# A change to a kernel

A Trainium2 kernel in Tile. Each change is traced through the code before it is run; then its result is given, and at the end why.

## The inputs

From the reference program:

~~~python
D_MODEL = 1024
BATCH = 1
SEQ = 1024
DEPTH = 1
DEC_BATCH = 8
DEC_SEQ = 16
PAST_LEN = 512
CHUNK = 64
EPS = 1e-6
SSD_HEADS = 16
SSD_HEAD_DIM = 64
D_SSM = SSD_HEADS * SSD_HEAD_DIM
SSD_GROUPS = 2
D_STATE = 128
CONV_W = 4
D_CONV = D_SSM + 2 * SSD_GROUPS * D_STATE
FOX_HEADS = 8
FOX_HEAD_DIM = 64
D_FOX = FOX_HEADS * FOX_HEAD_DIM
Q_BLOCK = 128
D_MIX = D_SSM + D_FOX
SPLIT_SIZES = (D_SSM, D_CONV, SSD_HEADS, D_FOX, D_FOX, D_FOX, FOX_HEADS)
D_IN_PROJ = sum(SPLIT_SIZES)
D_FF = 4 * D_MODEL
kernel_name = "hybrid_ssd_fox_streaming_step"
_first_inputs = setup_inputs
_narrow_inputs = setup_inputs
~~~

The reference program's inputs, by name, type and shape:

~~~text
x_prompt: float32 [1, 1024, 1024]
x_sample: float32 [8, 16, 1024]
cache_k: float32 [1, 8, 512, 8, 64]
cache_v: float32 [1, 8, 512, 8, 64]
cache_logf: float32 [1, 8, 512, 8]
state_ssm: float32 [1, 8, 16, 64, 128]
state_conv: float32 [1, 8, 3, 1536]
norm1_w: float32 [1, 1024]
w_in: float32 [1, 1024, 4120]
conv_w: float32 [1, 4, 1536]
conv_b: float32 [1, 1536]
dt_bias: float32 [1, 16]
A_log: float32 [1, 16]
D_skip: float32 [1, 16]
ssd_norm_w: float32 [1, 1024]
f_bias: float32 [1, 8]
q_norm_w: float32 [1, 64]
k_norm_w: float32 [1, 64]
w_out: float32 [1, 1536, 1024]
norm2_w: float32 [1, 1024]
w_up: float32 [1, 1024, 4096]
w_down: float32 [1, 4096, 1024]
~~~

## The kernel

This version passes the check below. Parts that the changes do not touch are left out, as marked.

~~~python
from contextlib import ExitStack, contextmanager
import concourse.bass as bass
import concourse.tile as tile
from concourse import mybir
F32 = mybir.dt.float32
BF16 = mybir.dt.bfloat16
F32R = mybir.dt.float32r
I32 = mybir.dt.int32
AF = mybir.ActivationFunctionType
ALU = mybir.AluOpType
AX = mybir.AxisListType
PSUM = bass.MemoryType.PSUM
DRAM = bass.MemoryType.DRAM
P = 128
D_MODEL = 1024
SEQ = 1024
NB = 8
TS = 16
PAST = 512
T = SEQ + NB * TS
NT = T // P
NTP = SEQ // P
TB = 384
NTB = T // TB
KD = D_MODEL // P
HS = 16
HF = 8
DF = 4096
EPS = 1e-6
NEG = -1e30
NS = 2
MS = 5
NX = 5
MA = 2
MB = 0
FS = 6.0
M1 = 7
GS = 1
GB = 2
MY = 2
SB = 4
XB = 1
NF = DF // 256
TC = T // 4
NC = 2
ORDER = (1, 2, 5, 6, 7, 3, 4)
class Parts:
    def __init__(self, hi, lo):
        self.hi, self.lo = hi, lo
    def __getitem__(self, i):
        part, k = i
        return self.hi[:, k] if part == 0 else self.lo[k // 2][:, k % 2]
class Trunk:
    def __init__(self, nc, tc, I, O):
        self.nc, self.tc, self.I, self.O = nc, tc, I, O
        self.n = 0
    def pool(self, name, bufs=1, side="left", space=None):
        kw = dict(name=name, bufs=bufs, reuse_waits="tile")
        if space is not None:
            kw["space"] = space
        else:
            kw["side"] = side
        g = self.tc.tile_pool(**kw)
        return g
    def t(self, pool, shape, dt, tag, bufs=None):
        self.n += 1
        kw = {} if bufs is None else {"bufs": bufs}
        return pool.tile(shape, dt, tag=tag, name=f"{tag}_{self.n}", **kw)
    def psum(self, tag):
        if tag == "t" and self.turn:
            tag = self.turn[0]
            self.turn = self.turn[::-1]
        return self.t(self.pp[tag], [P, 512], F32, tag)
    @contextmanager
    def later(self, by=1000000):
        self.tc.cur_priority += by
        try:
            yield
        finally:
            self.tc.cur_priority -= by
    def rsqrt(self, pool, v, out, n):
# ... lines 82 to 89 left out
        for it in range(3):
            nc.vector.tensor_tensor(a, y, y, op=ALU.mult)
            nc.vector.tensor_tensor(a, a, xh, op=ALU.mult)
            nc.vector.scalar_tensor_tensor(out if it == 2 else y, a, 1.5, y, op0=ALU.add, op1=ALU.mult)
    def split(self, src, n, raw_pool, pool, tag, bufs, lo="v"):
        nc = self.nc
        raw = self.t(raw_pool, [P, n], F32, "wraw")
        nc.sync.dma_start(raw, src)
        w = self.t(pool, [P, 2, n], F32R, tag, bufs)
        nc.scalar.activation(w[:, 0, :], raw, AF.Copy)
        eng = nc.vector if lo == "v" else nc.gpsimd
        eng.tensor_tensor(w[:, 1, :], raw, w[:, 0, :].bitcast(F32), op=ALU.subtract)
        return w
    def mm(self, out, lhsT, rhs, start, stop):
        self.nc.tensor.matmul(out, lhsT, rhs, start=start, stop=stop)
    def consts(self):
        nc, I = self.nc, self.I
# ... lines 107 to 141 left out
    def params(self):
        nc, I, cp = self.nc, self.I, self.cp
        nc.sync.dma_start(self.bias24, I["bias24"].partition_broadcast(P))
        self.dsk = self.t(cp, [P, 8], F32, "dsk")
        nc.sync.dma_start(self.dsk, I["dsk"])
        self.snw = self.t(cp, [P, 8], F32, "snw")
        nc.sync.dma_start(self.snw, I["snw"])
        nc.vector.tensor_scalar(self.snw, self.snw, 0.5, None, op0=ALU.mult)
        self.w2 = self.t(self.cp0, [P, KD], F32, "w2")
        nc.sync.dma_start(self.w2, I["n2w"])
    def hi_tile(self, tb, dt):
        return self.t(self.xa if tb == 0 else self.xp, [P, KD, TB], dt, f"xh{tb}", 1)
    def lo_tile(self, tb, i, dt):
        return self.t(self.xa if tb == 0 else self.xp, [P, 2, TB], dt, f"xl{tb}{i}", 1)
    def load_x(self, tb, pr):
        nc, I = self.nc, self.I
# ... lines 158 to 197 left out
        nc, I, O, c = self.nc, self.I, self.O, self.c
# ... lines 199 to 298 left out
    def gates(self):
        nc, I, O, c = self.nc, self.I, self.O, self.c
        with self.pool("g1", 1) as p:
            N = NT * 24
# ... lines 303 to 326 left out
    def scans(self):
        nc, I, c = self.nc, self.I, self.c
        cp, dp = self.cp, self.dp
        with self.pool("sc1", 1) as p:
# ... lines 331 to 419 left out
            nc.sync.dma_start(self.nckTd, nT)
    def put_row(self, k, r, src):
        d = {"q1": self.QS, "k1": self.KS}.get(k)
        if d is None:
            d = self.rows[k][:, r, :, :]
        else:
            d = d[:, d.shape[1] - 4 + r, :].rearrange("h (i t) -> h i t", t=P)
        self.nc.sync.dma_start(d.rearrange("h i t -> i h t"), src)
    def product(self, ps, ws, xh):
        for k in range(KD):
            w = ws[k // 4]
            o = (k % 4) * P
            self.mm(ps[:, :TB], w[:, 0, o:o + P], xh[0, k], k == 0, False)
            self.mm(ps[:, :TB], w[:, 0, o:o + P], xh[1, k], False, False)
            self.mm(ps[:, :TB], w[:, 1, o:o + P], xh[0, k], False, k == KD - 1)
    def dense_in(self, order):
        nc, I, O, c = self.nc, self.I, self.O, self.c
        p = self.dtmp
        for cb in order:
# ... lines 439 to 475 left out
            yield 11.7
    def dense_z(self, tbs):
        nc, I = self.nc, self.I
        for cb in range(8):
# ... lines 480 to 491 left out
    def fox_operands(self, g, h, n, p, bufs, x="", big=None):
# ... lines 493 to 495 left out
        for w, src in (("k", self.KS[2 * g + h]), ("q", self.QS[2 * g + h])):
# ... lines 497 to 511 left out
    def fox_max(self):
# ... lines 513 to 523 left out
        for g in range(4):
            for h in range(2):
                r = self.fox_operands(g, h, 1, p, 1)
                for bank in (((0, 0), (2, 0)), ((1, 0), (5, 1)), ((3, 0),), ((4, 0),), ((4, 1), (6, 1)),
# ... lines 528 to 531 left out
                    for i, a in bank:
                        W = (i + 1) * P
# ... lines 534 to 573 left out
    def fox_prompt(self):
# ... lines 575 to 577 left out
        for g in range(4):
# ... lines 579 to 587 left out
            for h in range(2):
                if g == 2 and h == 1:
                    big = self.hi_tile(1, F32R).rearrange("p k t -> p (k t)")
                    big = [big[:, i * SEQ:(i + 1) * SEQ] for i in range(3)]
                    big.append(self.t(self.xp, [P, T], F32R, "r1b", 1)[:, 0:SEQ])
                    ops.append(self.fox_operands(g, h, 2, None, 1, "", big))
                else:
                    s = 1 - h if g == 3 else h
                    ops.append(self.fox_operands(g, h, 2, (self.fxr, self.fx2)[s], 1, str(s)))
            ol = []
            for a in range(2):
                ol.append(self.t(p, [P, 2, 512], F32, "ol", 2))
                for h in range(2):
                    nc.sync.dma_start(ol[a][64 * h:64 * h + 64, 1],
                                      self.lid[2 * g + h, 4 * a:4 * a + 4, :].rearrange("i t -> (i t)").partition_broadcast(64))
            for h in range(2):
                x, y = slice(64 * h, 64 * h + 64), slice(64 - 64 * h, 128 - 64 * h)
                r, v = ops[h], vs[h]
                for a in range(2):
                    o, li = ol[a][:, 0], ol[a][:, 1]
                    po = self.psum("mo"[a])
                    J = 4 * a + 4
                    for j in range(J):
# ... lines 611 to 624 left out
                        if n % 2 == 0:
                            nc.vector.tensor_copy(eh[:, 0, w], ps[:, w])
                        nc.vector.tensor_tensor(eh[:, 1, w], ps[:, w], eh[:, 0, w].bitcast(F32), op=ALU.subtract)
                        q = slice(lo - 512 * a, 512)
                        both = v[:, j].rearrange("p a d -> p (a d)")
# ... lines 630 to 634 left out
                    if h == 1:
                        nc.vector.tensor_tensor(o, o, li, op=ALU.mult)
                        st = self.t(p, [P, 2, 512], F32R, "st", 2)
                        nc.scalar.activation(st[:, 0, :], o, AF.Copy)
                        nc.vector.tensor_tensor(st[:, 1, :], o, st[:, 0, :].bitcast(F32), op=ALU.subtract)
                        if g == 3:
                            self.mo.append(st)
                            continue
                        for tb, t0, f0, n0 in ((0, 0, 0, 384), (1, 0, 384, 128)) if a == 0 else ((1, 128, 0, 256), (2, 0, 256, 256)):
                            nc.scalar.dma_start(self.mFd[g][tb][:, :, t0:t0 + n0], st[:, :, f0:f0 + n0].bitcast(F32))
    def fox_sample(self):
        nc, I, c = self.nc, self.I, self.c
        p = self.fsp
        if True:
# ... lines 649 to 682 left out
            for b in range(NB):
# ... lines 684 to 687 left out
                D = self.t(p, [P, PAST + P], F32, "D")
# ... lines 689 to 727 left out
            for g in range(4):
                st = self.t(p, [P, 2, P], F32R, "st", 2)
                nc.scalar.activation(st[:, 0], oS[:, g], AF.Copy)
                nc.vector.tensor_tensor(st[:, 1], oS[:, g], st[:, 0].bitcast(F32), op=ALU.subtract)
                nc.sync.dma_start(self.mFd[g][2][:, :, TB - P:TB], st.bitcast(F32))
            yield 0.1
    def ssd_load(self, g, ch, sx, nb):
        nc, p = self.nc, self.sp
        acsT = self.acsTd.rearrange("(c h) t -> c h t", h=HS)
        M = self.t(p, [P, 8, P], F32, "M", 3)
        nc.sync.dma_start(M, acsT[ch, 8 * g:8 * g + 8, :].partition_broadcast(P))
        bt = self.t(p, [P, P], F32, "bt", 2)
        nc.sync.dma_start(bt, self.bcD[g][ch])
        ct = self.t(self.sps if sx else p, [P, P], F32, "ct" + sx, nb)
        nc.sync.dma_start(ct, self.bcD[2 + g][ch])
        x = self.t(p, [P, 4, P], F32, "x", 2)
        nc.sync.dma_start(x, self.xD[g][ch].rearrange("b p t -> p b t"))
        return M, bt, ct, x
    def ssd_diag(self, g, ch, sx, nb, st=None):
# ... lines 747 to 749 left out
        E = None
        if smp:
            E = self.t(self.sps, [P, 4, P], F32, "E" + sx, nb)
# ... lines 753 to 755 left out
            nc.scalar.activation(E, E, AF.Exp)
        elif st is not None:
            ch_ = self.t(self.sp2, [P, 8, P], F32, "ch", 2)
            nc.scalar.activation(ch_, M, AF.Exp)
# ... lines 760 to 783 left out
        for j in range(4):
            for e in range(2):
                h = 2 * j + e
                out = pd[64 * e:64 * e + 64, j * P:(j + 1) * P]
                self.mm(out, xd[:, h, :], M[:, h, :], True, st is None)
                if st is not None:
                    self.mm(out, st[:, h * 64:(h + 1) * 64], ch_[:, h, :], False, True)
        y = self.t(self.sps if smp else p, [P, 4, P], F32, "y" + sx, 1 if smp else 2)
# ... lines 792 to 812 left out
    def ssd_sample(self):
        nc, I, O, c, p = self.nc, self.I, self.O, self.c, self.sps
        fl = lambda a: a.rearrange("p a b -> p (a b)")
        for g in range(2):
            y, ct, E, bk, xt = self.ssd_diag(g, NTP, "s", 1)
            D = self.t(self.dp, [NB, 4, TS, 640], F32, f"xbD{g}")
            for n, (src, w, o) in enumerate(((xt, 512, 0), (bk, P, 512))):
                for k, tag in enumerate(("my", "z")):
                    st = fl(self.t(self.mtp, [P, 4, P], F32, tag, 2))[:, 0:w]
                    if k == 0:
                        hi = st
                        nc.scalar.activation(hi.bitcast(F32R), src, AF.Copy)
                    else:
                        nc.gpsimd.tensor_tensor(st.bitcast(F32R), src, hi, op=ALU.subtract)
                    for q in ((k, k + 2), (2 * k, 2 * k + 1))[n]:
                        nc.scalar.dma_start(D[:, q, :, o:o + w], st)
            yield
            for q in range(2):
# ... lines 831 to 842 left out
                for i in range(4):
                    b = 4 * q + i
                    ts = slice(b * TS, (b + 1) * TS)
                    o4 = po.rearrange("p (j x) -> p j x", x=P)[:, :, 32 * i + TS * (i % 2):32 * i + TS * (i % 2) + TS]
                    nc.vector.tensor_tensor(E[:, :, ts], o4, E[:, :, ts], op=ALU.mult)
                ts = slice(q * 64, q * 64 + 64)
                nc.vector.tensor_tensor(y[:, :, ts], y[:, :, ts], E[:, :, ts], op=ALU.add)
                for i in range(4):
                    b = 4 * q + i
                    if b % 2 == 0:
                        S = self.t(p, [P, 640], F32R, "xb", XB)
# ... lines 854 to 881 left out
    def norm_ssd(self, tb, tag):
# ... lines 883 to 892 left out
        for g in range(2):
            rb = self.t(p, [P, TB], F32, f"rb{g}", 1)
            self.bcast_tok(p, rv[:, 3 * g:3 * g + 3], rb, tag, [self.t(p, [P, 4, P], F32R, x, 2)[:, 0:3] for x in ("z", "my")])
            for i in (2 * g, 2 * g + 1):
                ys = []
                for j in range(2):
                    k = 2 * i + j
                    ys.append(self.t(p, [P, 4, P], F32, "z", 2).rearrange("p a b -> p (a b)")[:, 0:TB])
                    nc.vector.scalar_tensor_tensor(ys[j], self.yz[i][:, j], self.snw[:, k:k + 1], rb, op0=ALU.mult, op1=ALU.mult)
                m.lo.append(self.lo_tile(tb, i, F32R))
                for j in range(2):
                    k = 2 * i + j
                    nc.scalar.activation(m[0, k], ys[j], AF.Copy)
                    nc.vector.tensor_tensor(m[1, k], ys[j], m[0, k].bitcast(F32), op=ALU.subtract)
    def out_ssd(self, tb):
        nc = self.nc
        mx = self.ms[tb]
        if tb == 1:
            self.x21, self.x22 = self.hi_tile(0, F32), [self.lo_tile(0, i, F32) for i in range(4)]
            x2 = Parts(self.x21, self.x22)
            self.x2 = [None] + [[x2[part, k] for k in range(KD)] for part in range(2)]
        for m in range(KD):
            xx = self.t(self.dz, [P, TB], F32, "zr", 2) if tb == 0 else self.x2[tb][m]
# ... lines 916 to 928 left out
    def out_fox(self):
# ... lines 930 to 932 left out
        for tb in range(NTB):
            tags = (("ka1", "kb1", "qa1"), ("qb1", "eh", "eh"), ("eh", "eh", "ol", "ol"))[tb]
            mf.append([])
            for k, tag in enumerate(tags):
                f = F32 if tag == "ol" else F32R
                m = self.t(self.fx2 if tag[1:] in ("a1", "b1") else self.fxp, [P, 2, 512], f, tag, {"eh": 4, "ol": 2}.get(tag, 1))
                m = m[:, :, 0:P if k == 3 else TB]
                src = self.mFd[k][tb][:, :, TB - P:TB] if k == 3 else self.mFd[k][tb]
                nc.sync.dma_start(m if tag == "ol" else m.bitcast(F32), src)
                mf[tb].append([(m.bitcast(F32R) if tag == "ol" else m, 0)])
        a, b = self.mo
        mf[0].append([(a[:, :, 0:TB], 0)])
        mf[1].append([(a[:, :, TB:512], 0), (b[:, :, 0:256], 128)])
        mf[2][3].insert(0, (b[:, :, 256:512], 0))
        mf[2][3][1] = (mf[2][3][1][0], 256)
        accs = [self.t(self.mtp, [P, TB], F32, f"rb{tb}", 1) for tb in range(2)]
        self.room = self.t(self.xap, [P, 2, 2 * TC], F32, "XA60")
        self.diag = self.t(self.xap, [P, 3, TB], F32R, "XA50")
        accs.append(self.room[:, 0, 0:TB])
        self.accs = accs
        for tbs in ((0, 1), (2,)):
            for m in range(KD):
                w = self.split(self.I["wof"][m], 512, self.wr, self.wp, "w", 4, "v")
                for tb in tbs:
                    xx, acc = self.x2[tb][m], accs[tb]
                    if tb == 0:
# ... lines 959 to 961 left out
                    for k in range(4):
                        o = k * P
                        for i, (x, t) in enumerate(mf[tb][k]):
                            out = ps[:, t:t + x.shape[2]]
                            self.mm(out, w[:, 0, o:o + P], x[:, 0, :], k == 0, False)
                            self.mm(out, w[:, 0, o:o + P], x[:, 1, :], False, False)
                            self.mm(out, w[:, 1, o:o + P], x[:, 0, :], False, k == 3 and i == len(mf[tb][k]) - 1)
                    with self.later(-1010000):
                        nc.vector.tensor_tensor(xx, ps[:, :TB], xx, op=ALU.add)
                        nc.gpsimd.dma_start(self.x2r[m][:, tb * TB:(tb + 1) * TB], xx)
                        if m == 0:
                            nc.scalar.activation(acc, xx, AF.Square)
                        else:
                            sq = self.t(self.mtp, [P, 4, P], F32, ("z", "my")[n % 2], 2).rearrange("p a b -> p (a b)")[:, 0:TB]
                            nc.scalar.activation(sq, xx, AF.Square)
                            nc.vector.tensor_tensor(acc, acc, sq, op=ALU.add)
            if tbs[0] == 0:
                with self.later(-1010000):
                    rb = self.norm2(tbs)
                self.XA = {i: self.block("A", i) for i in (1, 2, 3, 0)}
                with self.later(-1010000):
                    self.made_a = self.chain("A", ((0, (1, 2)), (1, (0, 3))), rb, self.XA)
                    self.rb = rb
    def norm2(self, tbs):
        nc = self.nc
        N = 3 * len(tbs)
        if N == 6:
            p, ps = self.mtp, self.psum("t")
        else:
            p, banks = self.x2p, self.bank2()
            ps = banks[:, 0]
        for n, tb in enumerate(tbs):
            for j in range(3):
                self.mm(ps[:, 3 * n + j:3 * n + j + 1], self.accs[tb][:, j * P:(j + 1) * P], self.c["ones"][:, 0:1], True, True)
        v = self.t(p, [P, 6], F32, "v", 1)[:, 0:N]
        rv = self.t(p, [P, 6], F32, "rv", 1)[:, 0:N]
        nc.vector.tensor_scalar(v, ps[:, 0:N], 1.0 / D_MODEL, EPS, op0=ALU.mult, op1=ALU.add)
        self.rsqrt(p, v, rv, N)
        rbs = []
        for n, tb in enumerate(tbs):
            if N == 6:
                rb = self.t(p, [P, TB], F32, f"rb{tb}", 1)
                self.bcast_tok(p, rv[:, 3 * n:3 * n + 3], rb, "om"[tb],
                               [self.t(p, [P, 4, P], F32R, x, 2)[:, 0:3] for x in ("z", "my")])
            else:
                rb = self.room[:, 1, 0:TB]
                self.bcast_tok(p, rv, rb, None, [self.diag[:, i].rearrange("p (a b) -> p a b", b=P) for i in range(2)], banks[:, 1])
            if N == 6:
                self.nc.scalar.activation(self.room[:, tb, TB:TB + TB - TC], rb[:, TC:TB], AF.Copy)
            rbs.append(rb)
        return rbs
    def chain(self, part, blocks, rbs, X):
        nc = self.nc
        pin = self.tc.keep_in_program_order
        lo = []
        for tb, ops in blocks:
            for p in range(KD // 2):
                src = self.pieces(part, p // 2, tb % 2)[p % 2]
                for k in (2 * p, 2 * p + 1):
                    x = self.x2[tb][k][:, 0:TC]
                    pin(nc.vector.scalar_tensor_tensor(x, x, self.w2[:, k:k + 1], rbs[tb][:, 0:TC], op0=ALU.mult, op1=ALU.mult))
                t = X[ops[p // 2]][p % 2]
                nc.scalar.activation(t[:, 0], src, AF.Copy)
                lo.append((t, src))
                if len(lo) > 1:
                    self.lo_part(*lo.pop(0))
        return self.lo_part(*lo.pop(0))
    def lo_part(self, t, src):
        return self.tc.keep_in_program_order(
            self.nc.vector.tensor_tensor(t[:, 1], src, t[:, 0].bitcast(F32), op=ALU.subtract))
    def scaled_rest(self, tb, rb):
        for k in range(KD):
            self.nc.vector.scalar_tensor_tensor(self.g3[:, k, (TB - TC) * tb:(TB - TC) * (tb + 1)], self.x2[tb][k][:, TC:TB],
                                                self.w2[:, k:k + 1], rb, op0=ALU.mult, op1=ALU.mult)
    def pieces(self, part, half, c):
        if (part, c) == ("B", 0):
            return [self.x22[2 * half + i][:, :, 0:TC] for i in range(2)]
        x = {("A", 0): self.x20, ("A", 1): self.x21, ("B", 1): self.g3}[part, c]
        return [x[:, 4 * half + 2 * i:4 * half + 2 * i + 2, 0:TC] for i in range(2)]
    def block(self, part, i):
        return [self.place(part, i, j, F32R) for j in range(2)]
    def place(self, part, i, j, dt):
        return self.t(self.xap if part == "A" else self.xbp, [P, 2, 2, TC], dt, f"X{part}{i or 4}{j}")
    def operand(self, part, i, X):
        nc = self.nc
        b11, b12 = self.pieces(part, 0, 0), self.pieces(part, 0, 1)
        b21, b22 = self.pieces(part, 1, 0), self.pieces(part, 1, 1)
        src, minus = {1: (b11, None), 2: (b21, None), 0: (b12, None), 3: (b22, None),
                      5: (b11, (b12, b11)), 6: (b11, (b22, b11)), 7: (b12, (b22, b12)), 4: (b21, (b21, b11))}[i]
        for j in range(2):
            if minus is not None:
                self.tc.keep_in_program_order(nc.vector.tensor_tensor(src[j], minus[0][j], minus[1][j], op=ALU.subtract))
            hi, lo = X[j][:, 0], X[j][:, 1]
            nc.scalar.activation(hi, src[j], AF.Copy)
            nc.vector.tensor_tensor(lo, src[j], hi.bitcast(F32), op=ALU.subtract)
    def bank2(self):
        return self.t(self.pd, [P, 2, 512], F32, "D", 4)
    def raws(self, load, n, raw=None, plain=False):
        a = {}
        for ij, pool, tag in ((0, self.wr, "wraw"), (1, self.wr, "wraw"), (2, self.wr, "wraw"), (3, self.wr, "wraw") if plain else (3, self.wr2, "a22")):
            a[ij] = raw[ij] if raw is not None and ij < 3 else self.t(pool, [P, 512], F32, tag)[:, 0:n]
            nc = self.nc
            nc.sync.dma_start(a[ij], load(ij))
        return a[0], a[1], a[2], a[3]
    def parts(self, src, n, w=None):
        nc = self.nc
        if w is None:
            w = self.t(self.wp, [P, 2, 512], F32R, "w", 4)
        nc.scalar.activation(w[:, 0, 0:n], src, AF.Copy)
        nc.vector.tensor_tensor(w[:, 1, 0:n], src, w[:, 0, 0:n].bitcast(F32), op=ALU.subtract)
        return w
    def weights(self, load, n, raw=None, pin=lambda x: x):
        a11, a12, a21, a22 = self.raws(load, n, raw)
        v = self.nc.vector
        yield 1, self.parts(a11, n)
        yield 2, self.parts(a12, n)
        s1 = self.t(self.wr2, [P, 512], F32, "s1", 1)[:, 0:n]
        pin(v.tensor_tensor(s1, a21, a22, op=ALU.add))
        yield 5, self.parts(s1, n)
        s2 = self.t(self.wr2, [P, 512], F32, "s2", 1)[:, 0:n]
        v.tensor_tensor(s2, s1, a11, op=ALU.subtract)
        yield 6, self.parts(s2, n)
        pin(v.tensor_tensor(a21, a11, a21, op=ALU.subtract))
        yield 7, self.parts(a21, n)
        v.tensor_tensor(a12, a12, s2, op=ALU.subtract)
        yield 3, self.parts(a12, n)
        yield 4, self.parts(a22, n)
    def strassen(self, load, nk, rhs, ev, after=None, raw=None, pre=None, **kw):
        for i, w in self.weights(load, nk * P, raw, **kw):
            if i == 1 and pre is not None:
                pre()
            ps = self.bank2()
            for part in range(2):
                for k in range(nk):
                    hi, lo = rhs(i, part, k)
                    o = slice(k * P, (k + 1) * P)
                    out = ps[:, part, 0:TC]
                    self.mm(out, w[:, 0, o], hi, k == 0, False)
                    self.mm(out, w[:, 0, o], lo, False, False)
                    self.mm(out, w[:, 1, o], hi, False, k == nk - 1)
            ev(i, ps[:, :, 0:TC])
            if after is not None:
                after(i)
    def squared(self, h):
        nc = self.nc
        nc.scalar.activation(h, h, AF.Relu)
        nc.scalar.activation(h, h, AF.Square)
    def hidden_out(self, f, hb, ts, n):
        nc = self.nc
        def put(slot, x):
            go = lambda: nc.gpsimd.dma_start(self.Hd[f][:, slot], x)
            self.late.append(go) if f == NF - 1 else go()
        sub = lambda o, a, b: nc.vector.tensor_tensor(o, a, b, op=ALU.subtract)
        H = lambda b: hb[b]
        if n == 0:
            put(0, H(0))
        elif n == 3:
            put(2, H(3))
        elif n == 1:
            sub(ts[0], H(1), H(0))
            put(3, ts[0])
            sub(ts[1], H(3), ts[0])
            put(4, ts[1])
            sub(ts[2], H(3), H(1))
            put(5, ts[2])
        else:
            put(1, H(2))
            sub(ts[3], H(2), ts[1])
            put(6, ts[3])
    def up_plain(self, f, A, B):
        nc, I = self.nc, self.I
        halves = lambda part, i, dt: [self.place(part, i, j, dt) for j in range(2)]
        hb = [x[:, j] for x in halves("B", (6, 7)[f], F32) for j in range(2)]
        if f:
            ws = [x.rearrange("p a b t -> p (a b t)")[:, 0:1024].rearrange("p (a b) -> p a b", a=2)
                  for x in [self.place("A", i, 1, F32R) for i in (5, 6)] + halves("A", 7, F32R)]
        else:
            ws = [None] * 4
        a = [self.parts(x, 512, w) for x, w in zip(self.raws(lambda ij: I["wu"][f, ij], 512, plain=True), ws)]
        for part, X in enumerate((A, B)):
            if f:
                groups = (((0, 0), (0, 1)), ((1, 0), (1, 1)))
            else:
                groups = (((0, 0), (1, 0)), ((0, 1), (1, 1)))
            for group in groups:
                banks = self.bank2()
                order = [(n, half, j) for half in range(2) for j in range(2) for n in range(2)]
                if f:
                    order.sort()
                for n, half, j in order:
                    row, col = group[n]
                    ps = banks[:, n, 0:TC]
                    w, x = a[2 * row + half], X[((1, 2), (0, 3))[col][half]][j]
                    for k in range(2):
                        o = slice((2 * j + k) * P, (2 * j + k + 1) * P)
                        self.mm(ps, w[:, 0, o], x[:, 0, k], half == j == k == 0, False)
                        self.mm(ps, w[:, 0, o], x[:, 1, k], False, False)
                        self.mm(ps, w[:, 1, o], x[:, 0, k], False, half == j == k == 1)
                    if half == j == 1:
                        h = hb[2 * row + col][:, part]
                        nc.scalar.activation(h, ps, AF.Relu)
                        nc.scalar.activation(h, h, AF.Square)
            yield
        ts = [x[:, j] for x in halves("B", 5, F32) for j in range(2)]
        for n in (0, 3, 1, 2):
            self.hidden_out(f, hb, ts, n)
        yield
    def up(self, f):
        nc, I = self.nc, self.I
        if f % 2 == 0:
            hb = self.t(self.x2p, [P, 4, 2, TB], F32, "x20")[:, :, :, 0:TC]
        else:
            hb = self.t(self.xa, [P, 4, 2, TB], F32, "xh0", 1)[:, :, :, 0:TC]
        ts = [self.lo_tile(0, j, F32)[:, :, 0:TC] for j in range(4)]
        add = lambda o, a, b: nc.vector.tensor_tensor(o, a, b, op=ALU.add)
        h = [hb[:, b] for b in range(4)]
        def done(n):
            self.squared(h[n])
            self.hidden_out(f, h, ts, n)
        def ev(i, ps):
            if i == 1:
                nc.scalar.activation(h[0], ps, AF.Copy)
                nc.scalar.activation(h[1], ps, AF.Copy)
            elif i == 2:
                add(h[0], ps, h[0])
                done(0)
            elif i == 5:
                nc.scalar.activation(h[3], ps, AF.Copy)
# ... lines 1190 to 1193 left out
                add(h[1], h[1], h[3])
                add(h[3], h[3], h[2])
                done(3)
            elif i == 3:
                add(h[1], ps, h[1])
                done(1)
            else:
                add(h[2], ps, h[2])
                done(2)
        def rhs(i, part, k):
            x = (self.XA, self.XB)[part][i][k // 2]
            return x[:, 0, k % 2], x[:, 1, k % 2]
        self.strassen(lambda ij: I["wu"][f, ij], 4, rhs, ev)
    def mlp(self):
        XA, XB = self.XA, {}
        self.XB = XB
        self.late = []
        for i in (1, 2, 0, 3):
            XB[i] = self.block("B", i)
        first, second = (self.up_plain(f, XA, XB) for f in range(2))
        next(first)
        next(second)
        with self.later(-1010000):
            rb, = self.norm2((2,))
            made_b = self.chain("B", ((2, (1, 2)),), {2: rb}, XB)
        for ins, tbs in ((self.made_a, (0, 1)), (made_b, (2,))):
            with self.tc.issue_after(ins.ins):
                for tb in tbs:
                    self.scaled_rest(tb, self.room[:, tb, TB:TB + TB - TC] if tb < 2 else rb[:, TC:TB])
        for i in (0, 3):
            self.operand("B", i, XB[i])
        next(first)
        next(first)
        next(second)
        for i in (5, 6, 4, 7):
            XA[i] = self.block("A", i)
            self.operand("A", i, XA[i])
        next(second)
        for i in (5, 6, 7, 4):
            XB[i] = self.block("B", i)
            self.operand("B", i, XB[i])
        for f in range(NC, NF):
            self.up(f)
    def hidden(self, f, i):
        n = ORDER.index(i)
        n = 2 * n + f % 4 if f % 4 < 2 else 7 * (f % 4) + n
        h = self.hs[f, i] = self.place("AB"[n // 2 % 2], ORDER[n // 4], n % 2, F32R)
        self.nc.gpsimd.dma_start(h[:, 1].bitcast(F32), self.Hd[f][:, (1, 2, 3, 5, 6, 7, 4).index(i)])
    def hidden_parts(self, f, i):
        nc = self.nc
        self.parted.add((f, i))
        h = self.hs[f, i]
        raw = h[:, 1].bitcast(F32)
        nc.scalar.activation(h[:, 0], raw, AF.Copy)
        nc.vector.tensor_tensor(h[:, 1], raw, h[:, 0].bitcast(F32), op=ALU.subtract)
    def yrows(self, q, x):
        y = self.y[q]
        for r in range(2):
            v = x(2 * q + r).rearrange("p (b t) -> p b t", t=TB)
            for c, d, o in ((0, v[:, 0, 0:TC], y[r][0][:, 0]), (0, v[:, 2, 0:TC], y[r][0][:, 1]),
                            (1, v[:, 1, 0:TC], y[r][1][:, 0]),
                            (1, v[:, :, TC:TB], y[r][1][:, 1].rearrange("p (b t) -> p b t", t=TB - TC))):
                yield r, c, d, o
    def load_y(self, q, eng):
        for r, c, d, o in self.yrows(q, lambda m: self.x2r[m]):
            eng.dma_start(o, d)
    def down(self, q, fs, first, last, after, **kw):
        nc, O = self.nc, self.O
        if first and q == 3:
            self.a2[q] = self.t(self.al, [P, 2, TC], F32, "a23")
        y, a2 = self.y[q], self.a2[q]
        raw = None
        if first and q == 0:
            r = self.t(self.al, [P, 2, TC], F32, "a23").rearrange("p a t -> p (a t)")
            raw = [self.t(self.al, [P, 256], F32, "a11"), r[:, 0:256], r[:, 256:512]]
        add = lambda o, a: nc.vector.tensor_tensor(o, a, o, op=ALU.add)
        def both(rc, a):
            if q in self.yw:
                o = self.yw[q]
                add(o[:, :, 1] if rc == "r" else o[:, 1], a.unsqueeze(1).to_broadcast([P, 2, 2, TC]))
            else:
                for j in range(2):
                    add(y[j][1] if rc == "r" else y[1][j], a)
        def out(r0, c0):
            if last:
                for r, c, d, o in self.yrows(q, lambda m: O["yT"][m * P:(m + 1) * P, :]):
                    if (r, c) == (r0, c0):
                        nc.sync.dma_start(d, o)
        def ev(i, ps):
            if i == 1:
                add(y[0][0], ps)
                if first:
                    nc.scalar.activation(a2, ps, AF.Copy)
                else:
                    add(a2, ps)
            elif i == 2:
                add(y[0][0], ps)
                out(0, 0)
            elif i == 5:
                both("r", ps)
            elif i == 6:
                add(a2, ps)
                if last:
                    add(y[0][1], a2)
                    both("c", a2)
            elif i == 7:
                both("c", ps)
                out(1, 1)
            elif i == 3:
                add(y[0][1], ps)
                out(0, 1)
            else:
                add(y[1][0], ps)
                out(1, 0)
        def rhs(i, part, k):
            h = self.hs[fs[k], i]
            assert (fs[k], i) in self.parted, (q, fs, fs[k], i)
            return h[:, 0, part], h[:, 1, part]
        ks = slice(fs[0] * P, (fs[-1] + 1) * P)
        self.strassen(lambda ij: self.I["wd"][q, ij, :, ks], len(fs), rhs, ev, after, raw, **kw)
    def mlp_down(self):
        self.hs = {}
        steps = [(0, 0, 1), (1, 0, 2), (2, 0, 3), (3, 0, 3), (0, 2, 4), (1, 3, 5), (2, 4, 6), (3, 4, 7), (0, 5, 8), (1, 6, 9),
                 (2, 7, 10), (3, 8, 11), (0, 9, 12), (1, 10, 12), (2, 11, 13), (3, 12, 15), (0, 13, 15), (2, 14, 15), (1, 13, 15)]
        end = {f: n for n, (q, a, b) in enumerate(steps) for f in range(a, b + 1)}
        nc = self.nc
        parts = [self.t(self.x2p, [P, KD, TC], F32, "g3")] + [self.t(p, [P, KD * TB], F32, n) for p, n in ((self.x2p, "x20"), (self.xa, "xh0"))]
        parts[1:] = [p.rearrange("p (a t) -> p a t", t=TC)[:, 0:KD + 2] for p in (x[:, 0:(KD + 2) * TC] for x in parts[1:])]
        self.yw = {q: p[:, 0:KD].rearrange("p (r c t) n -> p r c t n", r=2, c=2) for q, p in enumerate(parts)}
        self.y = {q: [[y[:, r, c] for c in range(2)] for r in range(2)] for q, y in self.yw.items()}
        lo = [self.lo_tile(0, j, F32)[:, :, 0:TC] for j in range(4)]
        self.y[3] = [lo[0:2], lo[2:4]]
        self.a2 = {q: self.t(self.al, [P, 2, TC], F32, f"a2{q}") for q in (0,)}
        for q in (1, 2):
            self.a2[q] = parts[q][:, KD:KD + 2]
        self.load_y(0, nc.sync)
        for i in ORDER:
            for f in range(2):
                self.hidden(f, i)
        for put in self.late:
            put()
        for i in ORDER:
            self.hidden(2, i)
        for i in ORDER:
            self.hidden(3, i)
        self.load_y(2, nc.gpsimd)
        self.load_y(3, nc.gpsimd)
        begin = {f: min(n for n, (q, a, b) in enumerate(steps) if a <= f <= b) for f in range(NF)}
        coming = [(f, i) for f in (2, 3) for i in ORDER]
        self.parted = set()
        for i in ORDER:
            for f in range(2):
                self.hidden_parts(f, i)
        wait = []
        for n, (q, a, b) in enumerate(steps):
            def after(i):
                wait.append([])
                for f in range(NF - 4):
                    if end[f] == n:
                        self.hidden(f + 4, i)
                        wait[-1].append((f + 4, i))
                if len(wait) > 4:
                    coming.extend(wait.pop(0))
                coming.sort(key=lambda fi: (begin[fi[0]], ORDER.index(fi[1])))
                for _ in range(2 if len(coming) > 3 else 1):
                    if coming:
                        self.hidden_parts(*coming.pop(0))
            kw = {}
            if n in (1, 2):
                kw["pin"] = self.tc.keep_in_program_order
            if n == 1:
                kw["pre"] = lambda: self.load_y(1, nc.sync)
            self.down(q, list(range(a, b + 1)), n < 4, b == NF - 1, after, **kw)
    def beside(self, a, b, n):
        for _ in a:
            for _ in range(n):
                next(b, None)
            yield
    def weave(self, dense, chain):
        for _ in chain:
            pass
        with self.later():
            for _ in dense:
                pass
    def build(self):
        nc, tc, I, O = self.nc, self.tc, self.I, self.O
        from itertools import chain
        with ExitStack() as es:
            self.cp0 = es.enter_context(self.pool("const0"))
            c1 = ExitStack()
            self.cp = cp = c1.enter_context(self.pool("const1", 1))
            self.dp = dp = es.enter_context(self.tc.tile_pool(name="dram", bufs=1, space=DRAM))
            sb, s3, s12 = ExitStack(), ExitStack(), ExitStack()
            pb = sb.enter_context(self.pool("psb", 2, space=PSUM))
            pt = s3.enter_context(self.pool("pst", 1, space=PSUM))
            self.turn = "tc"
            pc = s12.enter_context(self.pool("psc", 2, space=PSUM))
            self.pp = {"d": pb, "t": pt, "c": pt, "s": pc, "o": pc}
            ld = lambda pl, nm, shape, src: (lambda t: (nc.sync.dma_start(t, src), t)[1])(self.t(pl, shape, F32, nm))
            self.rstd1 = self.t(cp, [P, NT], F32, "rstd1")
            self.dt = self.t(cp, [P, NT, HS], F32, "dt")
# ... lines 1395 to 1406 left out
            self.mFd = [[self.t(dp, [P, 2, TB], F32, f"mFd{g}{tb}") for tb in range(NTB)] for g in range(4)]
            ws, xas, xs = ExitStack(), ExitStack(), ExitStack()
            self.wp = ws.enter_context(self.pool("w", 4, "right"))
            self.wr = ws.enter_context(self.pool("wr", 3, "right"))
            self.xa = xas.enter_context(self.pool("xa", 1, "right"))
            self.xp = xs.enter_context(self.pool("xh", 1, "right"))
            self.r1b = self.t(self.xp, [P, T], F32, "r1b")
            self.cF = self.t(cp, [P, NTP, HF], F32, "cF")
            self.nlc = self.t(cp, [P, NTP, HF], F32, "nlc")
            self.qkTd = self.t(dp, [P, 2, 4, P], F32, "qkTd")
            sc = ExitStack()
            self.c2 = sc.enter_context(self.pool("c2", 1))
            self.lf = self.t(self.c2, [P, NT, HF], F32, "lf")
            self.acs = self.t(self.c2, [P, NT, HS], F32, "acs")
# ... lines 1421 to 1426 left out
            self.turn = ""
            pc = s3.enter_context(self.pool("ps1", 1, space=PSUM))
            self.pp = {"d": pb, "t": pt, "u": pc, "s": pc, "o": pc, "c": pt, "m": pc}
            p3, sps, p4, fx_, fm, fr_ = (ExitStack() for _ in range(6))
            self.dz = p4.enter_context(self.pool("dz", 1, "right"))
            mt = ExitStack()
            self.mtp = mt.enter_context(self.pool("mt", 1))
            self.fmp = fm.enter_context(self.pool("fm", 1, "right"))
            fx = self.fox_max()
            with self.pool("dx", 1, "right") as self.dtmp, self.pool("fs", 2) as self.fsp:
                self.cwh = ld(self.dtmp, "cwh", [P, 12, 4], I["cw"])
                self.cbh = ld(self.dtmp, "cbh", [P, 12], I["cb"])
# ... lines 1439 to 1446 left out
                nc.gpsimd.dma_start(O["sconv_o"], self.scv)
            self.sp = p3.enter_context(self.pool("ssd", 2))
            self.sp2 = p3.enter_context(self.pool("ssc", 2))
            self.sps = sps.enter_context(self.pool("sps", 2))
            self.mtags = "um"
            with self.later():
                self.dense_z((0,))
                self.dense_z((1, 2))
# ... lines 1455 to 1457 left out
            for ch in range(NTP):
                for g in range(2):
                    self.ssd(g, ch, st[g])
                    for _ in range(NS):
                        next(smp, None)
                    if ch == MS and g == 1:
                        for _ in smp:
                            pass
                        sps.close()
                        self.fxs = fr_.enter_context(self.pool("fxs", 1, "right"))
                    for _ in range(NX):
                        next(fx, None)
                if ch == MA:
                    for _ in fx:
                        pass
                    fm.close()
                    self.fxr = fr_.enter_context(self.pool("fxr", 1, "right"))
                if MB <= ch < MB + 3:
                    self.mix_ssd(next(mixes))
                    if ch == MB + 2:
                        self.norm_ssd(0, "m")
            p3.close()
            self.fxp = fx_.enter_context(self.pool("fx", 2))
            self.fx2 = fx_.enter_context(self.pool("fx2", 1))
            fp = self.fox_prompt()
            def some_fox(step):
                while step > 0:
                    u = next(fp, None)
                    if u is None:
                        break
                    step -= u
# ... lines 1489 to 1494 left out
            for _ in fp:
                pass
            with self.later():
                for tb in range(NTB):
                    self.out_ssd(tb)
            fr_.close()
            p4.close()
            xs.close()
            self.x2p = xas.enter_context(self.pool("x2", 1, "right"))
            self.x20 = self.t(self.x2p, [P, KD, TB], F32, "x20")
            self.x2[0] = [self.x20[:, k] for k in range(KD)]
            self.g3 = self.t(self.x2p, [P, KD, TC], F32, "g3")
            xo, xb = ExitStack(), ExitStack()
            self.xap = xo.enter_context(self.pool("XA", 1, "right"))
            with self.later():
                self.out_fox()
            fx_.close()
# ... lines 1512 to 1514 left out
            sb.close()
            self.pd = es.enter_context(self.pool("psD", 4, space=PSUM))
            self.wr2 = es.enter_context(self.pool("wr2", 2))
            self.al = es.enter_context(self.pool("AL", 1))
            self.xbp = xb.enter_context(self.pool("XB", 1))
            with self.later():
                self.mlp()
            with self.later():
                self.mlp_down()
            xb.close()
# ... lines 1525 to 1527 left out
def layout(inp):
    import numpy as np
    g = {k: np.asarray(v) for k, v in inp.items()}
    a = {}
# ... lines 1532 to 1534 left out
    oz, oc, od, oq, ok, ov, of = 0, 1024, 2560, 2576, 3088, 3600, 4112
    gs = []
    for i in range(4):
# ... lines 1538 to 1540 left out
        m = np.concatenate(cols, 1)
        gs.append(m.reshape(KD, P, -1).transpose(1, 0, 2).reshape(P, -1))
    a["wq0"] = gs[0]
    a["wq"] = np.stack(gs[1:])
# ... lines 1545 to 1566 left out
OUTS = {"yT": (D_MODEL, T), "kx": (NT, P, 512), "vx": (NT, P, 512), "lf": (P, NT, HF), "pssm": (P, 1024),
        "sssm": (NB, P, 1024), "pconv": (P, 12, 3), "sconv_o": (P, 12, NB, 3)}
def kernel(**inputs):
    import numpy as np
    import concourse.bacc as _bacc
    from concourse.bass_utils import run_bass_kernel_spmd as _run
    nc = _bacc.Bacc("TRN2", target_bir_lowering=False, num_devices=1)
    arrays = layout(inputs)
    I = {k: nc.dram_tensor("in_" + k, v.shape, mybir.dt.from_np(v.dtype), kind="ExternalInput").ap()
         for k, v in arrays.items()}
    O = {k: nc.dram_tensor("out_" + k, s, F32, kind="ExternalOutput").ap() for k, s in OUTS.items()}
    with tile.TileContext(nc, schedule_with_timeline_sim=True) as tc:
        Trunk(nc, tc, I, O).build()
    res = _run(nc, [{"in_" + k: v for k, v in arrays.items()}], core_ids=[0]).results[0]
# ... lines 1581 to 1596 left out
~~~

## The check

Each version is built for the chip and then run in the instruction-level simulator with its race detector on. The run must end, and the outputs must be finite and agree with the reference within bounds. A version can fail by a data race, a semaphore race, a deadlock, NaN or inf, wrong values, a read of memory that it has not written, or a refusal by the build. The simulator fills memory that was never written with NaN and refuses most reads of bytes that still belong to an earlier tile. Tile gives a tile its slot at its first write; tiles of one tag take their slots in the order in which the code first writes them, while other ready work may be reordered; a deadlock over slots is found when the kernel is built.

## Change 1, to the kernel above

~~~diff
--- before.py
+++ after.py
@@ -1041,6 +1041,8 @@
     def block(self, part, i):
         return [self.place(part, i, j, F32R) for j in range(2)]
     def place(self, part, i, j, dt):
+        if part == "A" and i in (5, 6):
+            i, j = 5 + j, i - 5
         return self.t(self.xap if part == "A" else self.xbp, [P, 2, 2, TC], dt, f"X{part}{i or 4}{j}")
     def operand(self, part, i, X):
         nc = self.nc
@@ -1050,7 +1052,8 @@
                       5: (b11, (b12, b11)), 6: (b11, (b22, b11)), 7: (b12, (b22, b12)), 4: (b21, (b21, b11))}[i]
         for j in range(2):
             if minus is not None:
-                self.tc.keep_in_program_order(nc.vector.tensor_tensor(src[j], minus[0][j], minus[1][j], op=ALU.subtract))
+                with self.tc.issue_after(self.made_b.ins):
+                    nc.vector.tensor_tensor(src[j], minus[0][j], minus[1][j], op=ALU.subtract)
             hi, lo = X[j][:, 0], X[j][:, 1]
             nc.scalar.activation(hi, src[j], AF.Copy)
             nc.vector.tensor_tensor(lo, src[j], hi.bitcast(F32), op=ALU.subtract)
@@ -1070,18 +1073,21 @@
         nc.scalar.activation(w[:, 0, 0:n], src, AF.Copy)
         nc.vector.tensor_tensor(w[:, 1, 0:n], src, w[:, 0, 0:n].bitcast(F32), op=ALU.subtract)
         return w
-    def weights(self, load, n, raw=None, pin=lambda x: x):
+    def weights(self, load, n, raw=None, behind=None):
         a11, a12, a21, a22 = self.raws(load, n, raw)
         v = self.nc.vector
         yield 1, self.parts(a11, n)
         yield 2, self.parts(a12, n)
         s1 = self.t(self.wr2, [P, 512], F32, "s1", 1)[:, 0:n]
-        pin(v.tensor_tensor(s1, a21, a22, op=ALU.add))
+        with ExitStack() as es:
+            if behind is not None:
+                es.enter_context(self.tc.issue_after(behind))
+            v.tensor_tensor(s1, a21, a22, op=ALU.add)
         yield 5, self.parts(s1, n)
         s2 = self.t(self.wr2, [P, 512], F32, "s2", 1)[:, 0:n]
         v.tensor_tensor(s2, s1, a11, op=ALU.subtract)
         yield 6, self.parts(s2, n)
-        pin(v.tensor_tensor(a21, a11, a21, op=ALU.subtract))
+        v.tensor_tensor(a21, a11, a21, op=ALU.subtract)
         yield 7, self.parts(a21, n)
         v.tensor_tensor(a12, a12, s2, op=ALU.subtract)
         yield 3, self.parts(a12, n)
@@ -1134,7 +1140,7 @@
         hb = [x[:, j] for x in halves("B", (6, 7)[f], F32) for j in range(2)]
         if f:
             ws = [x.rearrange("p a b t -> p (a b t)")[:, 0:1024].rearrange("p (a b) -> p a b", a=2)
-                  for x in [self.place("A", i, 1, F32R) for i in (5, 6)] + halves("A", 7, F32R)]
+                  for x in halves("A", 6, F32R) + halves("A", 7, F32R)]
         else:
             ws = [None] * 4
         a = [self.parts(x, 512, w) for x, w in zip(self.raws(lambda ij: I["wu"][f, ij], 512, plain=True), ws)]
@@ -1162,7 +1168,7 @@
                         nc.scalar.activation(h, ps, AF.Relu)
                         nc.scalar.activation(h, h, AF.Square)
             yield
-        ts = [x[:, j] for x in halves("B", 5, F32) for j in range(2)]
+        ts = [x[:, j] for x in halves("B", 5 + f, F32) for j in range(2)]
         for n in (0, 3, 1, 2):
             self.hidden_out(f, hb, ts, n)
         yield
@@ -1215,8 +1221,8 @@
         next(second)
         with self.later(-1010000):
             rb, = self.norm2((2,))
-            made_b = self.chain("B", ((2, (1, 2)),), {2: rb}, XB)
-        for ins, tbs in ((self.made_a, (0, 1)), (made_b, (2,))):
+            self.made_b = self.chain("B", ((2, (1, 2)),), {2: rb}, XB)
+        for ins, tbs in ((self.made_a, (0, 1)), (self.made_b, (2,))):
             with self.tc.issue_after(ins.ins):
                 for tb in tbs:
                     self.scaled_rest(tb, self.room[:, tb, TB:TB + TB - TC] if tb < 2 else rb[:, TC:TB])
@@ -1245,7 +1251,7 @@
         h = self.hs[f, i]
         raw = h[:, 1].bitcast(F32)
         nc.scalar.activation(h[:, 0], raw, AF.Copy)
-        nc.vector.tensor_tensor(h[:, 1], raw, h[:, 0].bitcast(F32), op=ALU.subtract)
+        self.h_lo.append(nc.vector.tensor_tensor(h[:, 1], raw, h[:, 0].bitcast(F32), op=ALU.subtract))
     def yrows(self, q, x):
         y = self.y[q]
         for r in range(2):
@@ -1312,7 +1318,7 @@
         ks = slice(fs[0] * P, (fs[-1] + 1) * P)
         self.strassen(lambda ij: self.I["wd"][q, ij, :, ks], len(fs), rhs, ev, after, raw, **kw)
     def mlp_down(self):
-        self.hs = {}
+        self.hs, self.h_lo = {}, []
         steps = [(0, 0, 1), (1, 0, 2), (2, 0, 3), (3, 0, 3), (0, 2, 4), (1, 3, 5), (2, 4, 6), (3, 4, 7), (0, 5, 8), (1, 6, 9),
                  (2, 7, 10), (3, 8, 11), (0, 9, 12), (1, 10, 12), (2, 11, 13), (3, 12, 15), (0, 13, 15), (2, 14, 15), (1, 13, 15)]
         end = {f: n for n, (q, a, b) in enumerate(steps) for f in range(a, b + 1)}
@@ -1359,9 +1365,8 @@
                     if coming:
                         self.hidden_parts(*coming.pop(0))
             kw = {}
-            if n in (1, 2):
-                kw["pin"] = self.tc.keep_in_program_order
             if n == 1:
+                kw["behind"] = self.h_lo[2 * len(ORDER) - 1].ins
                 kw["pre"] = lambda: self.load_y(1, nc.sync)
             self.down(q, list(range(a, b + 1)), n < 4, b == NF - 1, after, **kw)
     def beside(self, a, b, n):
~~~

### Trace

1. The hunks in order.
 - `place`: for part "A" and i in (5, 6), remaps (i, j) to (5 + j, i - 5). It touches tags XA50, XA51, XA60 and XA61.
 - `operand`: the in-place subtraction loses `keep_in_program_order` and gains `issue_after(self.made_b.ins)`.
 - `weights`: parameter `pin` becomes `behind`. The s1 add may sit in an `issue_after`, and the a21 subtraction is unpinned.
 - `up_plain`: `ws` for f = 1 becomes `halves("A", 6)` plus `halves("A", 7)`; `ts` becomes B tag 5 + f.
 - `mlp`: `made_b` becomes an attribute.
 - `hidden_parts`: appends the subtraction to `h_lo`, which `mlp_down` creates empty.
 - `mlp_down`: kw for n == 1 gains `behind`; the pin for n in (1, 2) goes.

2. `place`, worked by hand. The tuple assignment evaluates its right side first. (5,0) gives 5, 0, so XA50. (5,1) gives 6, 0, so XA60. (6,0) gives 5, 1, so XA51. (6,1) gives 6, 1, so XA61. This is a one-to-one exchange of XA51 and XA60, so no two names collapse onto one tag. `i or 4` matters only for i = 0, which is not remapped.

3. Do the sizes still agree? TC = 288 and TB = 384. A place is 2·2·288·4 = 4608 bytes; `self.room`, tag XA60, is 2·576·4 = 4608; `self.diag`, tag XA50, is 3·384·4 = 4608. No tag grows, and no tag is new.

4. `ws` for f = 1. Before, it was (5,1), (6,1), (7,0), (7,1): XA51, XA61, XA70, XA71. Now `halves("A", 6)` gives (6,0) and (6,1), which map to XA51 and XA61. The four tags and their order are the same, so `room` and `diag` are not displaced while `norm2((2,))` still needs them. Each view takes 1024 of the 1152 elements, as `[:, 0:1024]` says.

5. Who holds the slots when `block("A", 5)` comes? Its tags are now XA50 (diag) and XA60 (room). The last readers of room are the chain for B with `rb = self.room[:, 1, 0:TB]` and `scaled_rest` for tb 0, 1, 2; all are traced before `for i in (5, 6, 4, 7)`. None of them reads a result of operand 5. So the hi write into XA60 waits only for earlier work. Block 6 takes XA51 and XA61, held by `ws` until the part-B matmuls of `second`; the `next(second)` that emits them stands just above the loop. Those matmuls read XB 1, 2, 0, 3 and `ws`, and write B7 through the evacuation. No cycle.

6. Could the operand read in `up` take the wrong bytes? `rhs` reads `self.XA[i][k // 2]`, the tile objects returned by `block`. `operand(part, i, XA[i])` writes X[0] and X[1] of the same list. Tag names do not enter, so the data follow the tiles.

7. Hidden loads. `hidden` places n = 8 as ("A", 5, 0) at XA50, n = 9 at XA60, n = 12 as ("A", 6, 0) at XA51, n = 13 at XA61. The previous holders are XA[5] for 8 and 9 and XA[6] for 12 and 13, released by products 5 and 6 of `up(15)`, all earlier. For f = 4 the number n equals that of f = 0, so (4, 5), for instance, uses the slot of (0, 5). `after(i)` emits it after product i of the step with `end[f] == n`, the last step that reads f. Middle trip: end[4] = 7, and `hidden(8, i)` follows the product of step 7. The exchange keeps this pairing.

8. `ts` for f = 1 on B6. Tags XB60 and XB61 hold `hb` of `first` (f = 0). Last readers of that `hb`: the subtractions and puts of `hidden_out(0, ...)`, emitted by the third `next(first)`. Second's `ts` is first written in its third `next`, later in the code. The puts of f = 0 are not deferred, since `self.late` is used only for f = 15. Then `block("B", 5)` waits for first's `ts`, `block("B", 6)` for second's `ts`, `block("B", 7)` for second's `hb`. Second's `hidden_out` depends on none of those blocks. Shapes: two places, each giving x[:, 0] and x[:, 1], four [P, 2, 288] views in F32. This closes.

9. `operand` without program order: can the in-place chain go wrong? The sequence for A is b11 = b12 - b11, then b11 = b22 - b11, then b21 = b21 - b11, then b12 = b22 - b12. Item 4 reads the b11 of item 6, and item 7 does not alter b11 or b21. Each hi activation and lo subtraction reads `src[j]` before it is overwritten in the code. These are ordinary RAW and WAR dependencies on tile bytes, which Tile tracks and waits for; they do not lean on the pin. The Trainium skill states, on the VectorE page, that a same-engine read after write is not safe merely by order, and here the order comes from the tracked dependencies, not from the removed pin.

10. Is `self.made_b` there when needed, and does the edge close a circle? `operand` with `minus` runs only for 5, 6, 7, 4, after `self.made_b = self.chain(...)`. The early calls for B 0 and 3 have `minus` None and never touch it. `made_b` is the last `lo_part` of chain B, a Vector instruction; it needs x22, rb and XB 1, 2. XB 1 and 2 are first tiles of their tags. The edges run from later instructions to an earlier one on the same engine.

11. `weights`: argument path. `down(..., **kw)` passes `behind` and `pre` to `strassen`, where `pre` is named and `behind` falls into its kw and reaches `weights(load, nk * P, raw, **kw)`. `up` passes neither. No yield stands inside the ExitStack, so the `issue_after` covers one add. No caller uses `pin=` any more.

12. Index of `h_lo`: 2·7 - 1 = 13. Before the steps loop, `hidden_parts` runs for 7 values of i times 2 of f, so entries 0 to 13 exist; entry 13 is (1, 4). Its `.ins` has the same form as `ins.ins` on `made_a`, a Vector instruction passed through the pin; the pin's default `lambda x: x` suggests it returns its argument, though its body is not printed. Entry 13 waits for the hidden load into XA61, released by product 6 of `up(15)`. None of that waits on step 1's s1.

13. Removed pins of step 1 and 2: can a slot deadlock appear? s1 and s2 have one buffer each, "wraw" three, "w" four, and "D" four; all are first written in code order, and each release hangs on work earlier than the next taker. Steps 3 onward and every `up` ran without pins on those tags. The a21 subtraction reads a11 and overwrites a21 after s1 has read it: a tracked WAR. The load of y for q = 1 through `pre` is unaltered.

14. Engine rules: every altered instruction keeps its operands, dtypes and engine. Matmul operands remain F32R places. Parts of `out_fox`, `build` and `norm_ssd` are left out; the printed lines show the users of XA50 and XA60 there, and nothing rests on the rest.

15. Weighing. The riskiest new access is the write of XA[5][1] into XA60, room's slot; it is closed because the readers of room, `scaled_rest` and chain B, precede `for i in (5, 6, 4, 7)` and need nothing from it. Second is `ts` on B6, closed by first's `hidden_out` being emitted earlier. All new order edges point backward on VectorE. No fault was found; a pass is expected, with the unseen scheduler as the remaining doubt.

Verdict before the run: it passes the check (chance of passing: 92 in 100).

### Result

The version passed the check. It also gave the right result on a Trainium2 chip.

## Why change 1 passed

A near version deadlocked:

~~~text
DeadlockException: Deadlock detected!
Tile g3_2218_14146 (needed by I-14154, InstDMACopy from kernel.py::1265) is waiting for a slot of tag 'g3' of pool 'x2' (bufs=1); all of that tag's slots are held by g3_1687_9391.
Tile XA60_1826_10230 (needed by I-10242, InstActivation from kernel.py::1073) is waiting for a slot of tag 'XA60' of pool 'XA' (bufs=1); all of that tag's slots are held by XA60_1700_9417.
Tile a22_1926_11236 (needed by I-11237, InstDMACopy from kernel.py::1067) is waiting for a slot of tag 'a22' of pool 'wr2' (bufs=2); all of that tag's slots are held by a22_1876_10748, a22_1901_10992.
[cut]
~~~

From that version to this one:

~~~diff
--- before.py
+++ after.py
@@ -1141,5 +1141,5 @@
         if f:
             ws = [x.rearrange("p a b t -> p (a b t)")[:, 0:1024].rearrange("p (a b) -> p a b", a=2)
-                  for x in [self.place("A", i, 1, F32R) for i in (5, 6)] + halves("A", 7, F32R)]
+                  for x in halves("A", 6, F32R) + halves("A", 7, F32R)]
         else:
             ws = [None] * 4
~~~

The easiest place to break was the weight storage of `up_plain` for f = 1. The new `place` turns ("A", 5, 1) into tag XA60, which `self.room` holds. `halves("A", 6, F32R) + halves("A", 7, F32R)` maps to XA51, XA61, XA70 and XA71, so `ws` stays off room and off diag (XA50).

The near version kept `[self.place("A", i, 1, F32R) for i in (5, 6)]`, which after the exchange means XA60 and XA61. Its message shows this: `XA60_1826_10230`, needed by an InstActivation at the activation in `parts`, waits while XA60_1700_9417 holds the only slot. That holder is likely room.

The likely rest of the cycle follows from the code. `second` takes the third and fourth "D" tiles; `norm2((2,))` takes the fifth, after them. Tiles of one tag are first written in code order, so norm2's banks wait for second's matmuls, which need the weights in XA60. Room is freed only after norm2, chain B and `scaled_rest`. The message's wait on g3 fits, since `scaled_rest` writes g3; its printed part does not show the D link.

The deciding rule, from the stated slot rules and the code: a tile must not take a slot whose release depends on that tile's own first write. The passing version also ran correctly on a chip.

The trace in hindsight. The forecast was right. Step 4 decided it: it mapped `halves("A", 6)` to XA51 and XA61 and found the old four tags unchanged, so room and diag are not displaced. It did not spell out the "D" order that would make a displacement fatal, and step 15 ranked the write of XA[5][1] and the `ts` move as riskier. Step 12 partly rested on a guess that the pin returns its argument; the pass settles that the build accepts this use of `.ins`. Step 14 noted left-out lines but said that nothing rests on them.

To carry over. When a change renames which tag a (part, index) pair maps to, recompute every caller that names tiles through that map, and check that no early borrower lands on a slot whose holder is released only after work queued behind the borrower.
